# A change to a kernel

A Trainium2 kernel in raw Bass. Each change is traced through the code before it is run; then its result is given, and at the end why.

## The inputs

From the reference program:

~~~python
D_MODEL = 1024
BATCH = 1
SEQ = 1024
DEPTH = 2
N_MIXERS = 2
N_SWA_LAYERS = (DEPTH + 1) // 2
N_DIFF_LAYERS = DEPTH // 2
HEAD_DIM = 64
QBLK = 128
SWA_HEADS = D_MODEL // HEAD_DIM
SWA_KV_HEADS = SWA_HEADS // 4
SWA_GROUP = SWA_HEADS // SWA_KV_HEADS
WINDOW = 128
KBLK = QBLK + 2 * WINDOW
SWA_QKV_WIDTH = (SWA_HEADS + 2 * SWA_KV_HEADS) * HEAD_DIM
DIFF_HEADS = D_MODEL // (2 * HEAD_DIM)
DIFF_VDIM = 2 * HEAD_DIM
DIFF_QKV_WIDTH = 2 * DIFF_HEADS * HEAD_DIM * 2 + DIFF_HEADS * DIFF_VDIM
N_GROUPS = 4
EXPERTS_PER_GROUP = 8
N_EXPERTS = N_GROUPS * EXPERTS_PER_GROUP
TOP_K = 2
D_EXPERT = D_MODEL // 2
MOE_BLK = 128
NORM_EPS = 1e-6
SUBLN_EPS = 1e-5
kernel_name = "hybrid_swa_diffattn_hmoe_encoder"
_drawn_inputs = setup_inputs
def setup_inputs(seed: int = 0) -> dict:
    key = jax.random.key(seed)
    ks = jax.random.split(key, 20)
    f32 = jnp.float32
    nrm = lambda k, shape, scale: jax.random.normal(k, shape, f32) * scale
    return {
        "x": jax.random.normal(ks[0], (BATCH, SEQ, D_MODEL), f32),
        "norm_mix": 1.0 + nrm(ks[1], (DEPTH, D_MODEL), 0.02),
        "norm_ffn": 1.0 + nrm(ks[2], (DEPTH, D_MODEL), 0.02),
        "swa_w_qkv": nrm(ks[3], (N_SWA_LAYERS, D_MODEL, SWA_QKV_WIDTH), D_MODEL ** -0.5),
        "swa_w_o": nrm(ks[4], (N_SWA_LAYERS, SWA_HEADS * HEAD_DIM, D_MODEL), (SWA_HEADS * HEAD_DIM) ** -0.5),
        "swa_sink": nrm(ks[5], (N_SWA_LAYERS, SWA_HEADS), 0.5),
        "diff_w_qkv": nrm(ks[6], (N_DIFF_LAYERS, D_MODEL, DIFF_QKV_WIDTH), D_MODEL ** -0.5),
        "diff_w_o": nrm(ks[7], (N_DIFF_LAYERS, DIFF_HEADS * DIFF_VDIM, D_MODEL), (DIFF_HEADS * DIFF_VDIM) ** -0.5),
        "diff_lambda": nrm(ks[8], (N_DIFF_LAYERS, 4, HEAD_DIM), 0.1),
        "diff_subln": 1.0 + nrm(ks[9], (N_DIFF_LAYERS, DIFF_VDIM), 0.02),
        "moe_w_group": nrm(ks[10], (DEPTH, D_MODEL, N_GROUPS), D_MODEL ** -0.5),
        "moe_b_group": nrm(ks[11], (DEPTH, N_GROUPS), 0.01),
        "moe_w_router": nrm(ks[12], (DEPTH, D_MODEL, N_EXPERTS), D_MODEL ** -0.5),
        "moe_b_router": nrm(ks[13], (DEPTH, N_EXPERTS), 0.01),
        "moe_w_gate": nrm(ks[14], (DEPTH, N_EXPERTS, D_MODEL, D_EXPERT), D_MODEL ** -0.5),
        "moe_w_up": nrm(ks[15], (DEPTH, N_EXPERTS, D_MODEL, D_EXPERT), D_MODEL ** -0.5),
        "moe_w_down": nrm(ks[16], (DEPTH, N_EXPERTS, D_EXPERT, D_MODEL), D_EXPERT ** -0.5),
        "final_norm": 1.0 + nrm(ks[17], (D_MODEL,), 0.02),
    }
def setup_inputs(seed=0):
    import zlib
    import numpy as np
    out = dict(_drawn_inputs(seed))
    spreads = {}
    factors = {}
    for name, (base, spread) in spreads.items():
        noise = np.random.default_rng([zlib.crc32(name.encode()), seed]).standard_normal(out[name].shape)
        drawn = base * np.exp(spread * noise) if base else spread * noise
        out[name] = jnp.asarray(drawn.astype(out[name].dtype))
    for name, factor in factors.items():
        out[name] = (out[name] * factor).astype(out[name].dtype)
    return out
~~~

## The kernel

This version passes the check below. Parts that the changes do not touch are left out, as marked.

~~~python
import math
from contextlib import ExitStack
import concourse.bass as bass
from concourse import mybir
F32 = mybir.dt.float32
F32R = mybir.dt.float32r
I32 = mybir.dt.int32
ALU = mybir.AluOpType
ACT = mybir.ActivationFunctionType
AX = mybir.AxisListType.X
P = 128
T = 1024
D = 1024
NT = T // P
KD = D // P
HALF = 512
# ... lines 17 to 28 left out
CAP = 96
# ... lines 30 to 69 left out
                    pool.sem_clear(range(a, b))
        for h in self.used:
            self.nc.release_semaphore(h)
        self.used = []
def setup(t):
    nc = t.nc
    keep = t.stack.enter_context
    t.x = keep(nc.sbuf_tensor("x_res", [P, NT, D], F32))
    t.ident = keep(nc.sbuf_tensor("ident", [P, P], F32))
    t.zero_col = keep(nc.sbuf_tensor("zero_col", [P, 1], F32))
    t.eps_col = keep(nc.sbuf_tensor("eps_col", [P, 1], F32))
    t.weight = keep(nc.sbuf_tensor("choice_weight", [P, 2, NT], F32))
    t.router = Router(t, keep)
    t.lam_loaded = t.lasting_sem("lam_loaded")
    t.gain = Gain(t, keep)
    t.out_slot = keep(nc.sbuf_tensor("choice_slot", [P, 2 * NT], I32))
    t.shared = keep(nc.sbuf_tensor("shared", [P, 3 * 4 * 3 * P], F32))
    t.first_back = [t.shared[:, i * D:(i + 1) * D] for i in range(EARLY)]
    t.first_gathered = [t.lasting_sem(f"first_back_{i}") for i in range(EARLY)]
    t.first_count = [0] * EARLY
    made = t.sem("const_made")
    with nc.Block() as block:
        @block.gpsimd
        def _(pool):
            pool.memset(t.ident[:, :], 0.0).then_inc(made, 1)
            pool.memset(t.zero_col[:, :], 0.0)
            pool.memset(t.eps_col[:, :], NORM_EPS)
            pool.wait_ge(made, 1)
            pool.affine_select(out=t.ident[:, :], in_=t.ident[:, :], compare_op=ALU.not_equal, fill=1.0,
                               base=0, pattern=[[-1, P]], channel_multiplier=1).then_inc(made, 1)
class Router:
    def __init__(self, t, keep):
        sb = lambda what, *shape: keep(t.nc.sbuf_tensor(f"router_{what}", [P, *shape], F32))
        self.w, self.b, self.gain = sb("w", KD, GROUPS + EXPERTS), sb("b", GROUPS + EXPERTS), sb("gain", KD)
        self.loaded = t.lasting_sem("router_loaded")
    def load(self, sp, args, i):
        cut = GROUPS
        by_block = lambda a: a.rearrange("(k p) n -> p k n", p=P)
        sp.dma_start(self.w[:, :, 0:cut], by_block(args["moe_w_group"][i])).then_inc(self.loaded, 16)
        sp.dma_start(self.w[:, :, cut:], by_block(args["moe_w_router"][i])).then_inc(self.loaded, 16)
        sp.dma_start(self.b[:, 0:cut], args["moe_b_group"][i].unsqueeze(0).broadcast_to((P, GROUPS))).then_inc(self.loaded, 16)
        sp.dma_start(self.b[:, cut:], args["moe_b_router"][i].unsqueeze(0).broadcast_to((P, EXPERTS))).then_inc(self.loaded, 16)
        sp.dma_start(self.gain[:, :], args["norm_ffn"][i].rearrange("(k p) -> p k", p=P),
                     allow_slow_non_contiguous=True).then_inc(self.loaded, 16)
class Gain:
    def __init__(self, t, keep):
        self.b, self.loaded = keep(t.nc.sbuf_tensor("gain_b", [P, D], F32)), t.lasting_sem("gain_loaded")
    def load(self, sp, gain):
        sp.dma_start(self.b[:, :], gain.broadcast_to((P, D))).then_inc(self.loaded, 16)
    def wait(self, eng, n):
        eng.wait_ge(self.loaded, 16 * (n + 1))
class Resident:
    def complete(self, eng, tt):
        pass
    def add(self, dve, tt):
        pass
class Loaded(Resident):
    def __init__(self, t, x_rows):
        self.t, self.x_rows = t, x_rows
        self.loaded = [t.sem(f"x_loaded_{i}") for i in range(NT // 2)]
    def load(self, sp):
        for i, loaded in enumerate(self.loaded):
            sp.dma_start(self.t.x[:, 2 * i:2 * i + 2, :], self.x_rows[2 * i * P:2 * (i + 1) * P, :]
                         .rearrange("(a p) n -> p a n", p=P)).then_inc(loaded, 16)
    def complete(self, eng, tt):
        eng.wait_ge(self.loaded[tt // 2], 16)
def gather_back(t, pool, m, into, landed):
    tt, c = divmod(m, 2)
    pool.indirect_dma_start(out=into, out_offset=None, in_=t.dram[1],
                            in_offset=bass.IndirectOffsetOnAxis(t.out_slot[:, c * NT + tt:c * NT + tt + 1], 0)).then_inc(landed, 16)
class Combined:
    def __init__(self, t, name, more=()):
        self.t, self.buffers = t, t.first_back + list(more)
        self.gathered = t.first_gathered + [t.sem(f"{name}_back_{i}") for i in range(len(more))]
        self.base = list(t.first_count) + [0] * len(more)
        for i in range(EARLY):
            t.first_count[i] += len(range(i, 2 * NT, len(self.buffers)))
        self.added = t.sem(f"{name}_added")
    def gather(self, pool):
        bufs = len(self.buffers)
        for m in range(EARLY, 2 * NT):
            if m >= bufs:
                pool.wait_ge(self.added, m - bufs + 1)
            gather_back(self.t, pool, m, self.buffers[m % bufs], self.gathered[m % bufs])
    def add(self, dve, tt):
        bufs = len(self.buffers)
        for c in range(TOP_K):
            m = 2 * tt + c
            dve.wait_ge(self.gathered[m % bufs], 16 * (self.base[m % bufs] + m // bufs + 1))
            if c:
                dve.wait_ge(self.added, m)
            dve.scalar_tensor_tensor(out=self.t.x[:, tt, :], in0=self.buffers[m % bufs],
                                     scalar=self.t.weight[:, c, tt:tt + 1], in1=self.t.x[:, tt, :],
                                     op0=ALU.mult, op1=ALU.add).then_inc(self.added, 1)
    def complete(self, eng, tt):
        eng.wait_ge(self.added, 2 * (tt + 1))
class Norm:
    def __init__(self, t, name, number, sb, banks, source, tiles_T=0, rows_dram=None, bufs=2):
        self.t, self.number, self.banks, self.source, self.rows_dram = t, number, banks, source, rows_dram
        self.tiles_T, self.bufs = tiles_T, bufs
        self.gain_b = t.gain.b
        self.scratch = sb(f"{name}_rows", [P, 1 + bufs, D], F32)
        self.junk, self.hn = self.scratch[:, 0, :], self.scratch[:, 1:1 + bufs, :]
        self.ssq = sb(f"{name}_ssq", [P, NT], F32)
        self.rms = sb(f"{name}_rms", [P, NT], F32)
        self.rstd = sb(f"{name}_rstd", [P, NT], F32)
        if tiles_T:
            self.hnT = sb(f"{name}_hnT", [P, KD, tiles_T * P], F32)
        else:
            self.hi, self.lo = sb(f"{name}_hi", [P, KD, T], F32R), sb(f"{name}_lo", [P, KD, T], F32R)
        s = lambda what: t.sem(f"{name}_{what}")
        self.squared, self.rms_ready, self.chain = s("squared"), s("rms_ready"), s("chain")
        self.hn_ready, self.turned, self.copied, self.used = s("hn_ready"), s("turned"), s("copied"), s("used")
        self.banks_read = self.copied if tiles_T else s("banks_read")
        self.rows_stored = [s(f"rows_stored_{i}") for i in range(bufs)] if rows_dram is not None else []
    def tile_T(self, tt):
        at = tt % self.tiles_T
        return self.hnT[:, :, at * P:(at + 1) * P]
    def turned_tile(self, tt):
        return self.banks[:, 2 * (tt % 2):2 * (tt % 2) + 2, :].rearrange("p b (k n) -> p (b k) n", k=4)
    def low_part(self, dve, tt):
        dve.wait_ge(self.copied, tt + 1)
        cols = slice(tt * P, (tt + 1) * P)
        dve.tensor_tensor(self.lo[:, :, cols], self.turned_tile(tt), self.hi[:, :, cols].bitcast(F32), ALU.subtract)\
           .then_inc(self.banks_read, 1)
    def sync_free(self, sp):
        sp.wait_ge(self.squared, NT)
        sp.wait_ge(self.turned, NT)
    def sync_store(self, sp):
        for tt in range(NT):
            sp.wait_ge(self.hn_ready, tt + 1)
            sp.dma_start(self.rows_dram[tt * P:(tt + 1) * P, :], self.hn[:, tt % self.bufs, :])\
              .then_inc(self.rows_stored[tt % self.bufs], 16)
    def sync_stored(self, sp):
        for stored in self.rows_stored:
            sp.wait_ge(stored, 16 * NT // self.bufs)
    def scalar(self, act, meanwhile=()):
        for tt in range(NT + 2):
            if tt < NT:
# ... lines 209 to 214 left out
                act.activation(self.rms[:, tt:tt + 1], self.ssq[:, tt:tt + 1], ACT.Sqrt, bias=self.t.eps_col[:, :],
                               scale=1.0 / D).then_inc(self.rms_ready, 1)
# ... lines 217 to 225 left out
    def vector(self, dve, meanwhile=(), second=None):
        self.source.add(dve, 0)
        if second:
            second()
        for tt in range(NT):
            if tt + 1 < NT:
                self.source.add(dve, tt + 1)
            dve.wait_ge(self.rms_ready, tt + 1)
            dve.reciprocal(self.rstd[:, tt:tt + 1], self.rms[:, tt:tt + 1]).then_inc(self.chain, 1)
# ... lines 235 to 242 left out
            if self.rows_dram is None:
                dve.scalar_tensor_tensor(out=self.hn[:, tt % self.bufs, :], in0=self.t.x[:, tt, :],
                                         scalar=self.rstd[:, tt:tt + 1], in1=self.gain_b[:, :], op0=ALU.mult, op1=ALU.mult)\
                   .then_inc(self.hn_ready, 1)
            else:
                dve.scalar_tensor_tensor(
                    out=self.hn[:, tt % self.bufs, :].rearrange("q (k p) -> q p k", k=KD),
                    in0=self.t.x[:, tt, :].rearrange("q (p k) -> q p k", k=KD), scalar=self.rstd[:, tt:tt + 1],
                    in1=self.gain_b[:, :].rearrange("q (p k) -> q p k", k=KD), op0=ALU.mult, op1=ALU.mult)\
# ... lines 252 to 259 left out
    def turn(self, pe, tt):
# ... lines 261 to 263 left out
        for k in range(KD):
            columns = slice(k, D, KD) if self.rows_dram is None else slice(k * P, (k + 1) * P)
            last = pe.transpose(self.banks[:, 2 * (tt % 2) + k // 4, k % 4 * P:(k % 4 + 1) * P],
                                self.hn[:, tt % self.bufs, columns], self.t.ident[:, :])
# ... lines 268 to 272 left out
class Projections:
# ... lines 274 to 281 left out
    def load(self, sp, step):
        raw = self.first_raw if isinstance(step, int) and step == 0 else self.raw
        at = 0
        for column, n in self.columns(step):
            sp.dma_start(raw[:, :, at:at + n], self.w_qkv[:, :, bass.ds(column, n)]).then_inc(self.loaded, 16)
# ... lines 287 to 323 left out
class OutProjection:
    def __init__(self, t, name, w_o, x_rows, projections, steps, banks):
# ... lines 326 to 333 left out
        self.landed = [s(f"landed_{i}") for i in range(3)]
    def staged(self, m):
        return self.norm.scratch[:, m % 3, :]
    def wait_staged(self, eng, m):
        eng.wait_ge(self.landed[m % 3], 16 * (m // 3 + 1))
    def sync(self, sp):
        sp.wait_ge(self.projections.lo_done, 3 * self.steps)
        for m in range(KD + NT):
# ... lines 342 to 344 left out
            sp.dma_start(self.staged(m), rows[at * P:(at + 1) * P, :]).then_inc(self.landed[m % 3], 16)
# ... lines 346 to 368 left out
    def vector(self, dve, tt):
        self.wait_staged(dve, KD + tt)
        dve.wait_ge(self.done, tt + 1)
        for n in range(2):
            cols = slice(n * HALF, (n + 1) * HALF)
            dve.tensor_tensor(self.t.x[:, tt, cols], self.banks[:, 2 * (tt % 2) + n, :], self.staged(KD + tt)[:, cols],
                              ALU.add).then_inc(self.added, 1)
def windowed_attention(t, gain, w_qkv, w_o, sink, x_rows, args):
# ... lines 377 to 383 left out
    before = [sum(tiles[:i]) for i in range(NT)]
    TILES = sum(tiles)
    with ExitStack() as ctx:
# ... lines 387 to 414 left out
        zero_rows = norm.gain_b[0:CAP, :]
# ... lines 416 to 425 left out
        with nc.Block() as block:
            @block.sync
            def _(sp):
# ... lines 429 to 435 left out
                sp.dma_start(spare_rows.rearrange("r c n -> c r n"), zero_rows.unsqueeze(1)
                             .broadcast_to((CAP, SPARE, D))).then_inc(spare_zeroed, 16)
# ... lines 438 to 502 left out
            def _(dve):
# ... lines 504 to 510 left out
                for h in range(QH):
                    last = dve.scalar_tensor_tensor(out=bias[:, h, :], in0=dist[:, :], scalar=-2.0 ** (-8.0 * (h + 1) / NQ),
                                                    in1=far[:, :], op0=ALU.mult, op1=ALU.add)
# ... lines 514 to 524 left out
                def group(g, last_group):
                    own = Step(dve, dve_own, OWN * g)
                    own(dve.tensor_copy(sink4[:, :], sinks[:, bass.ds(g * QH, QH)]))
# ... lines 528 to 533 left out
                    def masked_scores(i):
# ... lines 535 to 539 left out
                        for h in range(QH):
                            wait_apart(dve, scores, 4 * n + h + 1, scores_seen)
                            dve.tensor_tensor_reduce(probs[:, i % 3, h, 0:width], S[:, h, 0:width],
                                                     bias[:, h, first:first + width], 1.0, MASKED,
                                                     ALU.add, ALU.max, top4[:, i % 2, h:h + 1]).then_inc(biased, 1)
# ... lines 545 to 548 left out
                    def normalise(i):
                        n = 8 * g + i
                        dve.wait_ge(exp_done, n + 1)
                        own(dve.tensor_tensor(sum4[:, i % 2, :], sum4[:, i % 2, :], exs4[:, i % 2, :], ALU.add))
# ... lines 553 to 557 left out
                    def heads_out(i):
                        dve.wait_ge(pv_done, 8 * g + i + 1)
                        out = O[:, i % 2, :].rearrange("p (h n) -> p h n", h=QH)
                        for e, part in enumerate((slice(0, 64), slice(64, 128))):
                            last = dve.tensor_copy(oT[part, i, bass.ds(2 * g, 2), :], out[part, e:QH:2, :])
# ... lines 563 to 678 left out
def route(t, name, layer, moe):
# ... lines 680 to 683 left out
    with ExitStack() as ctx:
        sb = lambda *a: ctx.enter_context(nc.sbuf_tensor(*a))
        ps = lambda *a: ctx.enter_context(nc.psum_tensor(*a))
# ... lines 687 to 692 left out
        BUFS, router = 4, t.router
        gain_b = t.gain.b
        junk = sb(f"{name}_junk", [P, D], F32)
        hn = sb(f"{name}_rows", [P, BUFS, D], F32)
        xT = sb(f"{name}_xT", [P, 2, KD, P], F32)
        ssq, rms, rstd = (sb(f"{name}_{what}", [P, NT], F32) for what in ("ssq", "rms", "rstd"))
        w_sb = sb(f"{name}_w", [P, KD, NL], F32)
        lT = moe.xg[0:NL, 0:T]
# ... lines 701 to 734 left out
        squared, rms_ready, inverted, rows_ready = (s(n) for n in ("squared", "rms", "inverted", "rows_ready"))
# ... lines 736 to 738 left out
        rows_stored = [s(f"rows_stored_{i}") for i in range(BUFS)]
# ... lines 740 to 743 left out
        with nc.Block(no_gpsimd_drain=True) as block:
            @block.sync
            def _(sp):
                for piece in range(2):
                    moe.load(sp, 0, piece, 0)
                for tt in range(NT):
                    sp.wait_ge(rows_ready, tt + 1)
                    sp.dma_start(moe.hn_rows[tt * P:(tt + 1) * P, :], hn[:, tt % BUFS, :]).then_inc(rows_stored[tt % BUFS], 16)
# ... lines 752 to 754 left out
                for stored in rows_stored:
                    sp.wait_ge(stored, 16 * NT // BUFS)
            @block.gpsimd
            def _(pool):
# ... lines 759 to 765 left out
                for stored in rows_stored:
                    pool.wait_ge(stored, 16 * NT // BUFS)
# ... lines 768 to 770 left out
            def _(act):
# ... lines 772 to 775 left out
                for tt in range(NT):
# ... lines 777 to 787 left out
                    act.activation(rms[:, tt:tt + 1], ssq[:, tt:tt + 1], ACT.Sqrt, bias=t.eps_col[:, :],
                                   scale=1.0 / D).then_inc(rms_ready, 1)
# ... lines 790 to 813 left out
                    last.then_inc(logits_done, 1)
                def by_token(part):
                    pe.wait_ge(lT_ready, part + 1)
                    if part:
                        pe.wait_ge(act_in, part)
                    for tt in range(*PARTS[part]):
                        last = pe.transpose(R_ps[:, tt * NL:(tt + 1) * NL], lT[:, tt * P:(tt + 1) * P], t.ident[0:NL, 0:NL])
                    last.then_inc(lg_done, 1)
                def counts(part):
                    a, b = PARTS[part]
                    pe.wait_ge(hot_ready, part + 1)
                    last = NT + 1 if part == 0 else b
                    pe.matmul(C_ps[:, a * EXPERTS:last * EXPERTS], below_r[:, :], hots[:, a:last, :].rearrange("p a b -> p (a b)"),
                              start=(part == 0), stop=False)
                    for tt in range(a, b):
                        done = pe.matmul(C_ps[:, (tt + 1) * EXPERTS:(NT + 1) * EXPERTS], ones_r[:, :],
                                         hots[:, tt:tt + 1, :].broadcast_to((P, NT - tt, EXPERTS)),
                                         start=False, stop=(tt == NT - 1))
                    done.then_inc(counted, 1)
                turn(0)
                for tt in range(NT):
                    if tt + 1 < NT:
                        turn(tt + 1)
                    if tt == 0:
                        pe.wait_ge(w_scaled, 1)
                    logits(tt)
                    if tt == PARTS[1][0]:
                        by_token(0)
                by_token(1)
                pe.wait_ge(fixed, 1)
                counts(0)
                counts(1)
                for c in range(TOP_K):
                    pe.wait_ge(slots_hot, c + 1)
                    for a in range(c * NT, (c + 1) * NT):
                        last = pe.matmul(table_ps, place_hot[:, a, :], token_hot[:, a, :], start=(a == 0), stop=(a == 2 * NT - 1))
                last.then_inc(tabled, 1)
                pe.wait_ge(owners_counted, 1)
                pe.matmul(owner_ps, owner[:, :], t.ident[:, :], start=True, stop=True).then_inc(owners_turned, 1)
            @block.vector
            def _(dve):
                own = Step(dve, own_s)
                tt_, ts_, red = dve.tensor_tensor, dve.tensor_scalar, dve.tensor_reduce
                dve.wait_ge(router.loaded, 80 * (layer + 1))
                tt_(w_sb[:, :, :], router.w[:, :, :], router.gain[:, :].unsqueeze(2).broadcast_to((P, KD, NL)), ALU.mult)\
                    .then_inc(w_scaled, 1)
                dve.wait_ge(made, 5)
                own(dve.tensor_copy(count_up[:, :], count_i[:, :]))
                own(ts_(count_dn[:, :], count_up[:, :], -1.0, 64.0, ALU.mult, ALU.add))
                own(ts_(steps_of[:, :], count_up[:, 1:STEPS + 1], float(CAP), None, ALU.mult))
                own(dve.tensor_copy(at[:, :], at_i[:, :]))
                own(dve.tensor_copy(tile[:, :], tile_i[:, :, :].rearrange("p c a -> p (c a)")))
                own(dve.tensor_copy(moe.control[:, 1:1 + EXPERTS], count_up[0:1, 0:EXPERTS]))
                own(dve.memset(runs[:, :, :], 0.0))
                own(ts_(hots[:, :, :], ones[:, 0:1].unsqueeze(2).broadcast_to((P, NT + 1, EXPERTS)), 0.0, None, ALU.mult))
                own(dve.tensor_copy(ones_r[:, :], ones[:, :]))
                own(dve.tensor_copy(below_r[:, :], below[:, :]))
                dve.sem_inc(fixed, 1)
                flat = lambda a: a.rearrange("p a b -> p (a b)")
                by_tile = lambda a: a.rearrange("p (a b) -> p a b", b=EXPERTS)
                def rows_of(tt):
                    dve.wait_ge(rms_ready, tt + 1)
                    dve.reciprocal(rstd[:, tt:tt + 1], rms[:, tt:tt + 1]).then_inc(inverted, 1)
                    if tt == 0:
                        t.gain.wait(dve, 2 * layer + 1)
                    if tt >= BUFS:
                        dve.wait_ge(rows_stored[tt % BUFS], 16 * (tt // BUFS))
                    dve.wait_ge(inverted, tt + 1)
                    dve.scalar_tensor_tensor(
                        out=hn[:, tt % BUFS, :].rearrange("q (k p) -> q p k", k=KD),
                        in0=t.x[:, tt, :].rearrange("q (p k) -> q p k", k=KD), scalar=rstd[:, tt:tt + 1],
                        in1=gain_b[:, :].rearrange("q (p k) -> q p k", k=KD), op0=ALU.mult, op1=ALU.mult).then_inc(rows_ready, 1)
                def best_two(part):
                    a, b = PARTS[part]
                    n, cut = b - a, slice(a, b)
                    over_g = lambda x: x[:, cut].unsqueeze(2).broadcast_to((P, n, GROUPS))
                    over_e = lambda x: x[:, cut].unsqueeze(2).broadcast_to((P, n, EXPERTS))
                    tiled = lambda x, m: x.unsqueeze(1).broadcast_to((P, n, m))
                    dve.wait_ge(lg_done, part + 1)
                    own(tt_(lg[:, cut, :], R_ps[:, a * NL:b * NL].rearrange("p (a b) -> p a b", b=NL),
                            rstd[:, cut].unsqueeze(2).broadcast_to((P, n, NL)), ALU.mult))
                    own(tt_(lg[:, cut, :], lg[:, cut, :], tiled(router.b[:, :], NL), ALU.add))
                    groups = lg[:, cut, 0:GROUPS]
                    own(red(gm[:, cut], groups, AX, ALU.max))
                    tt_(gd[:, cut, :], groups, over_g(gm[:, :]), ALU.subtract).then_inc(act_in, 1)
                    own(tt_(gh[:, cut, :], groups, over_g(gm[:, :]), ALU.is_equal))
                    own(tt_(gs[:, cut, :], gh[:, cut, :], tiled(count_dn[:, 0:GROUPS], GROUPS), ALU.mult))
                    own(red(gm[:, cut], gs[:, cut, :], AX, ALU.max))
                    own(tt_(gh[:, cut, :], gs[:, cut, :], over_g(gm[:, :]), ALU.is_equal))
                    own(ts_(gh[:, cut, :], gh[:, cut, :], -1.0, -MASKED, ALU.add, ALU.mult))
                    own(tt_(le[:, cut, :].rearrange("p a (g e) -> p a g e", g=GROUPS),
                            lg[:, cut, GROUPS:NL].rearrange("p a (g e) -> p a g e", g=GROUPS),
                            gh[:, cut, :].unsqueeze(3).broadcast_to((P, n, GROUPS, PER_GROUP)), ALU.add))
                    for c in range(TOP_K):
                        own(red(top[:, c, cut], le[:, cut, :], AX, ALU.max))
                        own(tt_(seen[:, cut, :], le[:, cut, :], over_e(top[:, c, :]), ALU.is_equal))
                        own(tt_(seen[:, cut, :], seen[:, cut, :], tiled(count_dn[:, 0:EXPERTS], EXPERTS), ALU.mult))
                        own(red(code[:, c, cut], seen[:, cut, :], AX, ALU.max))
                        own(tt_(by_tile(hot[:, c, :])[:, cut, :], seen[:, cut, :], over_e(code[:, c, :]), ALU.is_equal))
                        if c == 0:
                            own(dve.scalar_tensor_tensor(out=le[:, cut, :], in0=by_tile(hot[:, 0, :])[:, cut, :], scalar=2 * MASKED,
                                                         in1=le[:, cut, :], op0=ALU.mult, op1=ALU.add))
                    wait_count(dve, counted, part)
                    tt_(hots[:, cut, :], by_tile(hot[:, 0, :])[:, cut, :], by_tile(hot[:, 1, :])[:, cut, :], ALU.add)\
                        .then_inc(hot_ready, 1)
                for tt in range(NT - 2):
                    rows_of(tt)
                best_two(0)
                rows_of(NT - 2)
                rows_of(NT - 1)
                best_two(1)
                tt_(diff[:, :], top[:, 1, :], top[:, 0, :], ALU.subtract).then_inc(act_in, 1)
                own(ts_(expert[:, :], code[:, :, :].rearrange("p a b -> p (a b)"), -1.0, 64.0, ALU.mult, ALU.add))
                dve.wait_ge(counted, 2)
                by_expert = pick[:, :, :].rearrange("p c (a b) -> p (c a) b", b=EXPERTS)
                own(tt_(pick[:, :, :], hot[:, :, :], C_ps[:, 0:NT * EXPERTS].unsqueeze(1).broadcast_to((P, 2, NT * EXPERTS)), ALU.mult))
                own(red(place[:, :], by_expert, AX, ALU.add))
                total = C_ps[:, NT * EXPERTS:(NT + 1) * EXPERTS]
                grid = over[:, :].rearrange("p (e j) -> p e j", j=STEPS)
                own(tt_(grid, total.unsqueeze(2).broadcast_to((P, EXPERTS, STEPS)),
                        steps_of[:, :].unsqueeze(1).broadcast_to((P, EXPERTS, STEPS)), ALU.is_gt))
                own(red(runs[:, 0, PAD:], grid, AX, ALU.add))
                own(dve.tensor_copy(first[:, :], runs[:, 0, PAD:]))
                shift, now = 1, 0
                while shift < EXPERTS:
                    own(tt_(runs[:, 1 - now, PAD:], runs[:, now, PAD:], runs[:, now, PAD - shift:PAD + EXPERTS - shift], ALU.add))
                    shift, now = 2 * shift, 1 - now
                running = runs[:, now, PAD:]
                own(tt_(first[:, :], running, first[:, :], ALU.subtract))
                own(tt_(by_expert, hot[:, :, :].rearrange("p c (a b) -> p (c a) b", b=EXPERTS),
                        first[:, :].unsqueeze(1).broadcast_to((P, 2 * NT, EXPERTS)), ALU.mult))
                own(red(extra0[:, :], by_expert, AX, ALU.add))
                ladder = stepped[:, :].rearrange("p (c j) -> p c j", j=STEPS)
                own(tt_(ladder, place[:, :].unsqueeze(2).broadcast_to((P, 2 * NT, STEPS)),
                        steps_of[:, :].unsqueeze(1).broadcast_to((P, 2 * NT, STEPS)), ALU.is_ge))
                own(red(more[:, :], ladder, AX, ALU.add))
                own(dve.scalar_tensor_tensor(out=place[:, :], in0=more[:, :], scalar=-float(CAP), in1=place[:, :],
                                             op0=ALU.mult, op1=ALU.add))
                own(tt_(extra0[:, :], extra0[:, :], more[:, :], ALU.add))
                own(dve.scalar_tensor_tensor(out=extra0[:, :], in0=extra0[:, :], scalar=float(EXPERTS - 1), in1=expert[:, :],
                                             op0=ALU.add, op1=ALU.subtract))
                own(dve.scalar_tensor_tensor(out=row[:, :], in0=more[:, :], scalar=0.0, in1=extra0[:, :],
                                             op0=ALU.is_gt, op1=ALU.mult))
                own(tt_(row[:, :], row[:, :], expert[:, :], ALU.add))
# ... lines 958 to 962 left out
                for c in range(TOP_K):
                    half = slice(c * NT, (c + 1) * NT)
                    tt_(place_hot[:, half, :], place[:, half].unsqueeze(2).broadcast_to((P, NT, CAP)),
                        count_up[:, :].unsqueeze(1).broadcast_to((P, NT, CAP)), ALU.is_equal).then_inc(slots_hot, 1)
                own(ts_(owner_cmp[:, :], running, at[:, :], None, ALU.is_le))
                red(owner[:, :], owner_cmp[:, :], AX, ALU.add).then_inc(owners_counted, 1)
                own(dve.scalar_tensor_tensor(out=slot_of_row[:, :], in0=row[:, :], scalar=float(CAP), in1=place[:, :],
                                             op0=ALU.mult, op1=ALU.add))
                own(dve.tensor_copy(t.out_slot[:, :], slot_of_row[:, :]))
                dve.wait_ge(act_out, 2)
                own(red(gsum[:, :], gd[:, :, :], AX, ALU.add))
                own(dve.reciprocal(pg[:, :], gsum[:, :]))
                own(ts_(den[:, :], ex[:, :], 1.0, None, ALU.add))
# ... lines 976 to 980 left out
                tt_(moe.table[:, :], L_ps[0:CAP, 0, 0:COLS], listed[:, :], ALU.add).then_inc(table_ready, 1)
                own(ts_(moe.control[:, 0:1], running[0:1, EXPERTS - 1:EXPERTS], float(EXPERTS - 3), None, ALU.add))
# ... lines 983 to 991 left out
def differential_attention(t, w_qkv, w_o, lambda_init, x_rows, args):
# ... lines 993 to 997 left out
    with ExitStack() as ctx:
# ... lines 999 to 1005 left out
        mix = sb("a1_mix", [P, 4, T], F32)
# ... lines 1007 to 1012 left out
        o_square = norm.gain_b[:, 0:VD]
# ... lines 1014 to 1038 left out
        with nc.Block() as block:
# ... lines 1040 to 1059 left out
            def _(act):
# ... lines 1061 to 1066 left out
                def head(h, last_head):
# ... lines 1068 to 1075 left out
                    def output_square(i):
# ... lines 1077 to 1079 left out
                        act.activation(o_square, o_rows[:, i, bass.ds(h, 1), :].rearrange("p a b -> p (a b)"), ACT.Square,
                                       bias=t.zero_col[:, :], accum_out=o_ss[:, i, bass.ds(h, 1)]).then_inc(o_squared, 1)
# ... lines 1082 to 1133 left out
            def _(dve):
                own = Step(dve, prep)
                def parameters():
# ... lines 1137 to 1139 left out
                    dve.tensor_reduce(lam_s[:, :], lam_2[:, :, :], AX, ALU.add).then_inc(lam_in, 1)
# ... lines 1141 to 1148 left out
                own(dve.tensor_scalar(lam_neg[:, :], lam_neg[:, :], -lambda_init, None, ALU.add))
# ... lines 1150 to 1152 left out
                def head(h, last_head):
                    own = Step(dve, dve_own, OWN * h)
                    def biased_scores(i):
# ... lines 1156 to 1158 left out
                        for c in range(2):
                            wait_apart(dve, scores, 2 * n + c + 1, scores_seen)
                            at = T - P - i * P
                            dve.tensor_tensor_reduce(probs[:, i % 2, c, :].rearrange("p (a b) -> p a b", a=2),
                                                     S[:, 2 * c:2 * c + 2, :],
                                                     bias[:, at:at + T].rearrange("p (a b) -> p a b", a=2), 1.0, MASKED,
                                                     ALU.add, ALU.max, top2[:, i % 2, c:c + 1]).then_inc(biased, 1)
                        dve.wait_ge(biased, 2 * n + 2)
                        dve.tensor_scalar(neg2[:, i % 2, :], top2[:, i % 2, :], -1.0, None, ALU.mult).then_inc(stats, 1)
                    def mix(i):
# ... lines 1169 to 1176 left out
                        dve.scalar_tensor_tensor(out=mixed[:, i % 2, :], in0=probs[:, i % 2, 1, :],
                                                 scalar=ratio[:, i % 2:i % 2 + 1], in1=probs[:, i % 2, 0, :],
                                                 op0=ALU.mult, op1=ALU.add).then_inc(mixed_ready, 1)
                    def head_out(i):
                        dve.wait_ge(pv_done, NT * h + i + 1)
                        dve.tensor_scalar(o_rows[:, i, bass.ds(h, 1), :].rearrange("p a b -> p (a b)"), O[:, i % 2, 0:VD],
# ... lines 1183 to 1314 left out
def final_norm(t, out):
    nc = t.nc
    BUFS = 8
    with ExitStack() as ctx:
        sb = lambda *a: ctx.enter_context(nc.sbuf_tensor(*a))
        back = sb("f_back", [P, BUFS - EARLY, D], F32)
        source = Combined(t, "f", [back[:, i, :] for i in range(BUFS - EARLY)])
        gain_b, junk = t.gain.b, sb("f_junk", [P, D], F32)
        rows = sb("f_rows", [P, NT, D], F32)
        ssq, rms, rstd = sb("f_ssq", [P, NT], F32), sb("f_rms", [P, NT], F32), sb("f_rstd", [P, NT], F32)
        squared, rms_ready, chain, ready, stored = (
            t.sem(f"f_{n}") for n in ("squared", "rms_ready", "chain", "ready", "stored"))
        with nc.Block() as block:
# ... lines 1328 to 1337 left out
            def _(act):
                for tt in range(NT):
# ... lines 1340 to 1345 left out
                    act.activation(rms[:, tt:tt + 1], ssq[:, tt:tt + 1], ACT.Sqrt, bias=t.eps_col[:, :],
                                   scale=1.0 / D).then_inc(rms_ready, 1)
            @block.vector
            def _(dve):
                source.add(dve, 0)
                for tt in range(NT):
                    if tt + 1 < NT:
                        source.add(dve, tt + 1)
                    dve.wait_ge(rms_ready, tt + 1)
                    dve.reciprocal(rstd[:, tt:tt + 1], rms[:, tt:tt + 1]).then_inc(chain, 1)
# ... lines 1356 to 1358 left out
                    dve.scalar_tensor_tensor(out=rows[:, tt, :], in0=t.x[:, tt, :], scalar=rstd[:, tt:tt + 1],
                                             in1=gain_b[:, :], op0=ALU.mult, op1=ALU.mult).then_inc(ready, 1)
class Experts:
    def __init__(self, t, name, w_gate, w_up, w_down, dram, ctx):
# ... lines 1363 to 1371 left out
        self.xg = sb(f"{name}_xg", [CAP, D], F32)
# ... lines 1373 to 1378 left out
    def load(self, sp, w, piece, expert, to=None):
        to = w if to is None else to
        k = KH if w == 2 else KD
        cut = slice(piece * PIECE, (piece + 1) * PIECE)
        rows = self.weights[w][expert].rearrange("(p k) n -> p (k n)", k=k) if isinstance(expert, int) else \
            self.weights[w][bass.ds(expert, 1)].rearrange("e (p k) n -> p (e k n)", k=k)
# ... lines 1385 to 1393 left out
    def gather(self, pool, rows):
        pool.indirect_dma_start(out=self.xg[:, :], out_offset=None, in_=self.hn_rows,
                                in_offset=bass.IndirectOffsetOnAxis(rows, 0)).then_inc(self.gathered, 16)
    def run(self, load_next):
        t, nc, name = self.t, self.t.nc, self.name
        with ExitStack() as ctx:
            sb = lambda *a: ctx.enter_context(nc.sbuf_tensor(*a))
            ps = lambda *a: ctx.enter_context(nc.psum_tensor(*a))
            self.hi.append(sb(f"{name}_hi_down", [P, KH * D], F32R))
            self.lo.append(sb(f"{name}_lo_down", [P, KH * D], F32R))
            hi, lo, lo_done = self.hi, self.lo, self.lo_done
            pick, xg, gathered = sb(f"{name}_pick", [CAP, 1], I32), self.xg, self.gathered
# ... lines 1406 to 1409 left out
            y = sb(f"{name}_y", [CAP, D], F32)
            G, U, HT = ps(f"{name}_G", [P, HALF], F32), ps(f"{name}_U", [P, HALF], F32), ps(f"{name}_HT", [P, HALF], F32)
            Y, XT = ps(f"{name}_Y", [P, 2, HALF], F32), ps(f"{name}_XT", [P, 2, HALF], F32)
# ... lines 1413 to 1428 left out
            with nc.Block(no_gpsimd_drain=True) as block:
                @block.sync
                def _(sp):
                    def load(w, piece, b, expert):
                        sp.wait_ge(lo_done[w], 2 * b + piece - 1)
                        self.load(sp, w, piece, expert)
                    def expert_of(b):
                        return sp.value_load(self.control[0:1, bass.ds(b + 1, 1)], min_val=0, max_val=EXPERTS - 1)
                    last = steady_blocks(sp) + 2
                    for w in range(3):
                        for piece in range(2):
                            load(w, piece, 1, 1)
                    second = expert_of(2)
                    for w in range(2):
                        for piece in range(2):
                            load(w, piece, 2, second)
                    with sp.Fori(2, last) as b:
                        following, expert = expert_of(b + 1), expert_of(b)
                        for w in range(2):
                            for piece in range(2):
                                load(w, piece, b + 1, following)
                        for piece in range(2):
                            load(2, piece, b, expert)
                    expert = expert_of(last)
                    for piece in range(2):
                        sp.wait_ge(lo_done[0], 2 * last + 1 + piece)
                        self.load(sp, 2, piece, expert, 0)
                    load_next(sp)
                @block.gpsimd
                def _(pool):
                    def gather(b):
                        pool.wait_ge(gathered, 16 * b)
                        pool.tensor_copy(pick[:, :], self.table[:, b:b + 1] if isinstance(b, int) else self.table[:, bass.ds(b, 1)])\
                            .then_inc(picked, 1)
                        pool.wait_ge(x_turned, b)
                        wait_apart(pool, picked, b, pick_seen)
                        self.gather(pool, pick[:, :])
                    def store(b):
                        pool.wait_ge(y_copied, b + 1)
                        rows = self.out_rows.rearrange("(r c) n -> r c n", c=CAP)
                        pool.dma_start(rows[b] if isinstance(b, int) else rows[bass.ds(b, 1)].rearrange("r c n -> (r c) n"),
                                       y[:, :]).then_inc(y_stored, 16)
                    last = steady_blocks(pool) + 2
                    for b in range(1, 4):
                        gather(b)
                    store(0)
                    with pool.Fori(2, last - 1) as b:
                        gather(b + 2)
                        store(b - 1)
                    for b in (last - 2, last - 1, last):
                        store(b)
                    wait_apart(pool, y_stored, 16 * (last + 1), pick_seen)
                    for m in range(EARLY):
                        gather_back(t, pool, m, t.first_back[m], t.first_gathered[m])
                def times(pe, out, left, right, K, N, piece):
                    (l_hi, l_lo), (r_hi, r_lo) = left, right
                    for k in range(piece * K // 2, (piece + 1) * K // 2):
                        rows = slice(k * CAP, (k + 1) * CAP)
                        for n in range(N // HALF):
                            cols = slice(k * N + n * HALF, k * N + (n + 1) * HALF)
                            pe.matmul(out[n], l_hi[:, rows], r_hi[:, cols], start=(k == 0), stop=False)
                            pe.matmul(out[n], l_lo[:, rows], r_hi[:, cols], start=False, stop=False)
                            last = pe.matmul(out[n], l_hi[:, rows], r_lo[:, cols], start=False, stop=(k == K - 1))
                    return last
                @block.tensor
                def _(pe):
                    def turn_x(b):
                        pe.wait_ge(gathered, 16 * (b + 1))
                        wait_count(pe, x_lo_done, 2 * b)
                        for half in range(2):
                            for k in range(4):
                                kk = 4 * half + k
                                last = pe.transpose(XT[:, half, k * CAP:(k + 1) * CAP], xg[:, kk * P:(kk + 1) * P],
                                                    t.ident[0:CAP, 0:CAP])
                        last.then_inc(x_turned, 1)
                    def turn_h(b):
                        pe.wait_ge(hid_done, b + 1)
                        wait_count(pe, h_lo_done, b)
                        for k in range(KH):
                            last = pe.transpose(HT[:, k * CAP:(k + 1) * CAP], hid[:, k * P:(k + 1) * P],
                                                t.ident[0:CAP, 0:CAP])
                        last.then_inc(h_turned, 1)
                    def down(b, last=False):
                        w = 0 if last else 2
                        pe.wait_ge(h_lo_done, b + 1)
                        wait_count(pe, y_copied, b)
                        for piece in range(2):
                            pe.wait_ge(lo_done[w], 2 * b + piece + (3 if last else 1))
                            times(pe, (Y[0:CAP, 0, :], Y[0:CAP, 1, :]), (h_hi, h_lo), (hi[w], lo[w]), KH, D, piece)\
                                .then_inc(down_done, 1)
                    def step(b, first, last):
                        pe.wait_ge(x_lo_done, 2 * b + 2)
                        if not first:
                            pe.wait_ge(gated_done, b)
                        for piece in range(2):
                            pe.wait_ge(lo_done[0], 2 * b + piece + 1)
                            times(pe, (G[0:CAP, :],), (x_hi, x_lo), (hi[0], lo[0]), KD, HIDDEN, piece).then_inc(gate_done, 1)
                        if not first:
                            turn_h(b - 1)
                            pe.wait_ge(hid_done, b)
                        for piece in range(2):
                            pe.wait_ge(lo_done[1], 2 * b + piece + 1)
                            times(pe, (U[0:CAP, :],), (x_hi, x_lo), (hi[1], lo[1]), KD, HIDDEN, piece).then_inc(up_done, 1)
                        if not last:
                            turn_x(b + 1)
                        if not first:
                            down(b - 1)
                    turn_x(0)
                    last = in_turn(pe, step)
                    turn_h(last)
                    down(last, True)
                @block.scalar
                def _(act):
                    def split(w, b, piece, first=False):
                        act.wait_ge(self.raw_loaded[w][piece], 16 * (b + 1))
                        if not first:
                            act.wait_ge((gate_done, up_done, down_done)[w], 2 * b + piece - 1)
                        self.high_part(act, w, piece)
                    def x_part(b):
                        act.wait_ge(x_turned, b + 1)
                        for half in range(2):
                            act.copy(x_hi[:, half * 4 * CAP:(half + 1) * 4 * CAP], XT[:, half, 0:4 * CAP]).then_inc(x_hi_done, 1)
                    def h_part(b):
                        act.wait_ge(h_turned, b + 1)
                        act.copy(h_hi[:, :], HT[:, 0:KH * CAP]).then_inc(h_hi_done, 1)
                    def y_part(b):
                        act.wait_ge(down_done, 2 * b + 2)
                        wait_count(act, y_stored, 16 * b)
                        act.copy(y[:, :].rearrange("q (n m) -> q n m", n=2), Y[0:CAP, :, :]).then_inc(y_copied, 1)
                    def step(b, first, last):
                        act.wait_ge(gate_done, 2 * b + 2)
                        wait_count(act, hid_done, b)
                        act.activation(gated[:, :], G[0:CAP, :], ACT.Silu, bias=t.zero_col[0:CAP, :]).then_inc(gated_done, 1)
                        if not first:
                            h_part(b - 1)
                        split(0, b + 1, 0)
                        split(0, b + 1, 1)
                        if not last:
                            split(1, b + 1, 0)
                            x_part(b + 1)
                            split(1, b + 1, 1)
# ... lines 1570 to 1582 left out
                def _(dve):
                    def x_part(b):
                        for half in range(2):
                            dve.wait_ge(x_hi_done, 2 * b + half + 1)
                            cut = slice(half * 4 * CAP, (half + 1) * 4 * CAP)
                            dve.tensor_tensor(x_lo[:, cut], XT[:, half, 0:4 * CAP], x_hi[:, cut].bitcast(F32), ALU.subtract)\
# ... lines 1589 to 1626 left out
def program(nc, args, out, stages=99):
    with ExitStack() as stack:
        t = Trunk(nc, stack)
        dram = lambda n, shape, dt: nc.dram_tensor(n, shape, dt, kind="Internal").ap()
        t.dram = (dram("hn_rows", (T, D), F32), dram("out_rows", (ROWS * CAP, D), F32))
# ... lines 1632 to 1641 left out
        if stages >= 3:
            differential_attention(t, args["diff_w_qkv"][0], args["diff_w_o"][0], 0.8 - 0.6 * math.exp(-0.3), dram("x_rows", (T, D), F32), args)
# ... lines 1644 to 1657 left out
def kernel(**inputs):
# ... lines 1659 to 1667 left out
    out = nc.dram_tensor("out_0_dram", (1, T, D), F32, kind="ExternalOutput").ap()
# ... lines 1669 to 1671 left out
~~~

## The check

Each version is built for the chip and then run in the instruction-level simulator with its race detector on. The run must end, and the outputs must be finite and agree with the reference within bounds. A version can fail by a data race, a semaphore race, a deadlock, NaN or inf, wrong values, a read of memory that it has not written, or a refusal by the build. The simulator fills memory that was never written with NaN and refuses most reads of bytes that still belong to an earlier tile.

## Change 1, to the kernel above

~~~diff
--- before.py
+++ after.py
@@ -136,7 +136,8 @@
 def gather_back(t, pool, m, into, landed):
     tt, c = divmod(m, 2)
     pool.indirect_dma_start(out=into, out_offset=None, in_=t.dram[1],
-                            in_offset=bass.IndirectOffsetOnAxis(t.out_slot[:, c * NT + tt:c * NT + tt + 1], 0)).then_inc(landed, 16)
+                            in_offset=bass.IndirectOffsetOnAxis(t.out_slot[:, c * NT + tt:c * NT + tt + 1], 0),
+                            compute_op=ALU.add).then_inc(landed, 16)
 class Combined:
     def __init__(self, t, name, more=()):
         self.t, self.buffers = t, t.first_back + list(more)
~~~

### Trace

1. The diff has one hunk, in `gather_back`. The indirect DMA on the pool queue gains `compute_op=ALU.add`. The source `t.dram[1]` (`out_rows`), the index column `t.out_slot[:, c * NT + tt:...]`, the destination `into` and the increment `landed, 16` keep their places. No shape, semaphore or allocation changes.

2. Is the operation legal for its queue? The Trainium skill's DMA page ties per-element accumulate to SWDGE, the queue that GpSimd issues on, and names indirect accumulating DMAs as well. Both sides are F32, so no cast enters, and the destination is SBUF. The builder's own argument checks are not printed. Nothing visible refuses the instruction.

3. What does it read now? Before the change, `into` was only written. The same page says that an accumulate reads its destination and writes it later. The result is `into = into_old + out_rows[slot]`, so each place must say who wrote `into_old`.

4. First trips, end of layer 0's experts: `for m in range(EARLY): gather_back(t, pool, m, t.first_back[m], t.first_gathered[m])`. `first_back[i]` is `t.shared[:, i*D:(i+1)*D]`, where `shared` has 3 * 4 * 3 * 128 = 4608 floats per partition. Does something zero it? `setup` memsets `ident`, `zero_col` and `eps_col` only. The shape 3 x 4 x 384 is that of `probs[:, i % 3, h, 0:width]` in windowed attention, with three slots, four heads and up to 384 keys. The line that binds `probs` is left out. If it is `shared`, middle tiles with width 384 fill all of each slot, and the old contents are finite. No printed line clears them before the gather.

5. Consumption: `scalar_tensor_tensor(out=self.t.x[:, tt, :], in0=self.buffers[m % bufs], scalar=self.t.weight[:, c, tt:tt + 1], in1=self.t.x..., mult, add)`. With m = 0 this adds weight * (stale + expert row) to x tile 0. A correct value would need stale = 0 in every element, which nothing provides.

6. Reuse inside `Combined`, taken in `final_norm` with BUFS = 8 and 2 * NT = 16 gathers. Trip m = 8 waits `added >= 1` and gathers into buffer 0. That buffer holds the result of m = 0. The new result is row(8) + row(0) + the older stale content. Middle trip m = 11 waits `added >= 4` and adds onto buffer 3. Last trip m = 15 waits `added >= 8` and adds onto buffer 7, which holds the row of m = 7. The DVE instruction reads a buffer and never clears it. So token tile 4, choice 0 (m = 8) also receives token tile 0's expert row with the wrong weight. This is certain on every schedule, whatever the buffer held at first.

7. Is the added read a race? The wait `pool.wait_ge(self.added, m - bufs + 1)` orders gather m after the add of m - bufs. That add itself waited for `16 * (base + m // bufs + 1)` on the buffer's semaphore, so the earlier DMA had fully landed. The read-modify-write is as ordered as the old write. Early gathers go to different slices with one semaphore each, and each DMA names an element once. The attention's use of `shared` belongs to an earlier block, and the early gathers stand behind Pool's wait on `y_stored`. No race appears.

8. Semaphore counts: every gather still adds 16. For buffer 0 in `final_norm`, base counts layer 0's reuse and m // 8 adds 0 or 1; these are as before. No deadlock or semaphore race follows.

9. Could the read meet NaN or a refusal? `f_back` is a fresh `sbuf_tensor` of [P, 8 - EARLY, D] with no writer before its first gather. Its bytes follow the release of attention and expert tensors, which very probably used that space, so the residue may be finite floats. If the simulator refuses leftovers of an earlier tensor, the read stops the run. The addresses are not printed, and the layer 1 buffers passed as `more` are left out too. Both possibilities stay open.

10. Weighing: the certain fault is the accumulation onto old contents, from layer 0's first gather and again at every buffer reuse. Its magnitude is that of whole expert rows, and it also disturbs layer 1's routing. Finite wrong values are the forecast. NaN or a refused read through `f_back` or the `more` buffers is the main alternative.

Verdict before the run: it gives wrong values (chance of passing: 2 in 100).

### Result

The version read memory that it had not written, or went out of bounds.

~~~text
RuntimeError: Attempt to read data for sbuf tensor a1_mix (id: 113) accessed memory that's potentially conflicting with
  - m0_hi_gate (line 1365, 
~~~

## Trying a fix

Step 9 found this fault among the `more` buffers: the refused read names `a1_mix` (id 113), over bytes of `m0_hi_gate`; the message is cut after line 1365. Steps 4 and 6 name the same missing zeros, so every gather needs a cleared destination.

~~~diff
--- before.py
+++ after.py
@@ -88,4 +88,6 @@
     t.first_gathered = [t.lasting_sem(f"first_back_{i}") for i in range(EARLY)]
     t.first_count = [0] * EARLY
+    t.back_zeroed = t.lasting_sem("back_zeroed")
+    t.zero_count = 0
     made = t.sem("const_made")
     with nc.Block() as block:
@@ -136,4 +138,7 @@
 def gather_back(t, pool, m, into, landed):
     tt, c = divmod(m, 2)
+    t.zero_count += 1
+    pool.memset(into, 0.0).then_inc(t.back_zeroed, 1)
+    pool.wait_ge(t.back_zeroed, t.zero_count)
     pool.indirect_dma_start(out=into, out_offset=None, in_=t.dram[1],
                             in_offset=bass.IndirectOffsetOnAxis(t.out_slot[:, c * NT + tt:c * NT + tt + 1], 0),
~~~

Each gather now adds its row onto zeros that have landed, in first and reused buffers alike. The memset follows the same `added` wait that freed the buffer, and the wait after it covers its completion. The count rises in trace order, outside any `Fori`. The remaining risks are the left-out body of `lasting_sem`, the semaphore total, and an ordering that the old DMA write had but the memset lacks. Chance of passing: 84 in 100.

The patched version passed the check.

The run bears out that zeros which have landed before each gather cure the fault under the simulator; the patched version was not run on a chip. The accumulate stays, and each gather now waits for its own memset on the pool queue. It gives up issuing the early gathers back to back: clearing the slices that are free together and waiting once for those memsets would also do. The fix text's sentence on the `added` wait holds only for gathers with `m >= bufs`. The gathers with a smaller m have no such wait: the memsets of the early ones follow Pool's wait on `y_stored`, and those of the others rest on the end of the earlier blocks. That `a1_mix` serves as a `more` buffer rests on a left-out line, but the patch adds only the cleared destination in front of `gather_back`'s DMA, and with it the refused read is gone.

## Why change 1 failed

The check's rule decides: most reads of bytes that still belong to an earlier tile are refused, and the accumulate's read of its destination is one of them. By the Trainium skill's DMA page an accumulate reads its destination and writes it later. Before the change the gather only wrote, so its own write was the first access to a fresh buffer and the leftovers did not matter. A chip would be harmed too (not run): it would add leftover contents to the expert rows, and at each buffer reuse the previous row.

The trace in hindsight. Step 9 reached the right place but closed it softly: "very probably used that space, so the residue may be finite floats". The check refuses most reads of leftover bytes of an earlier tensor, so finiteness does not help: here the accumulate's read of reused space gives a refusal.

Step 10 then ranked finite wrong values first. `back = sb("f_back", [P, BUFS - EARLY, D], F32)` and `for m in range(EARLY, 2 * NT)` are printed, and no writer stands before those gathers, so a run that reached them would have been refused. The printed `mix = sb("a1_mix", [P, 4, T], F32)`, with four row-sized slices, was not visited as a candidate for an earlier stop.

The arithmetic of step 6 holds, including the waits `added >= 1`, `4` and `8`. Its wrong values are a real second fault by the code, which no run showed alone.

To carry over. When a write-only DMA gains an accumulate operand, treat each destination as read and find who wrote those bytes under that tensor's name before the first transfer. In this simulator a freshly allocated buffer with no such writer is refused at that read if its bytes belong to an earlier tensor. Where each accumulating transfer should deliver its row alone, a reused buffer needs clearing again before each transfer.
